# A change to a kernel

A Trainium2 kernel in raw Bass. Each change is traced through the code before it is run; then its result is given, and at the end why.

## The inputs

From the reference program:

~~~python
D_MODEL = 1024
BATCH = 1
SEQ = 256
DEPTH = 2
DEC_BATCH = 1
DEC_SEQ = 64
PAST_LEN = 256
CHUNK = 64
MLA_HEADS = 8
Q_RANK = 256
KV_RANK = 256
NOPE_DIM = 64
ROPE_DIM = 32
V_DIM = 64
ROPE_THETA = 10000.0
Q_BLOCK = 128
ATTN_SCALE = (NOPE_DIM + ROPE_DIM) ** -0.5
MLSTM_HEADS = 4
MLSTM_DH = 128
MLSTM_WIDTH = MLSTM_HEADS * MLSTM_DH
GMLP_GROUPS = 4
GMLP_DG = 128
GMLP_WIDTH = GMLP_GROUPS * GMLP_DG
GMLP_CHUNK = 128
BRANCH_WIDTH = 512
N_BRANCH = 3
N_EXPERTS = 16
N_GROUPS = 4
EXPERTS_PER_GROUP = N_EXPERTS // N_GROUPS
TOP_K = 2
D_EXPERT = 256
D_SHARED = 256
DN_ALPHA = (2 * DEPTH) ** 0.25
DN_BETA = (8 * DEPTH) ** -0.25
EPS = 1e-5
IN_SIZES = (Q_RANK, KV_RANK, ROPE_DIM, MLSTM_WIDTH, MLSTM_WIDTH, MLSTM_WIDTH,
            MLSTM_HEADS, MLSTM_HEADS, MLSTM_WIDTH, GMLP_WIDTH, GMLP_WIDTH, N_BRANCH * D_MODEL)
D_IN = sum(IN_SIZES)
FGATE_OFF = sum(IN_SIZES[:7])
kernel_name = 'streaming_hybrid_mla_mlstm_gmlp_moe'
~~~

The reference program's inputs, by name, type and shape:

~~~text
x_prompt: float32 [1, 256, 1024]
x_sample: float32 [1, 64, 1024]
cache_mla_ckv: float32 [2, 1, 256, 256]
cache_mla_krope: float32 [2, 1, 256, 32]
state_mlstm_c: float32 [2, 1, 4, 128, 128]
state_mlstm_n: float32 [2, 1, 4, 128]
state_mlstm_m: float32 [2, 1, 4]
w_in: float32 [2, 1024, 6696]
b_in: float32 [2, 6696]
q_norm_g: float32 [2, 256]
kv_norm_g: float32 [2, 256]
w_uq: float32 [2, 256, 768]
w_ukv: float32 [2, 256, 1024]
gmlp_ln_g: float32 [2, 512]
gmlp_ln_b: float32 [2, 512]
gmlp_ws: float32 [2, 4, 128, 128]
gmlp_bs: float32 [2, 4, 128]
w_branch: float32 [2, 3, 512, 1024]
w_out: float32 [2, 1024, 1024]
ln1_g: float32 [2, 1024]
ln1_b: float32 [2, 1024]
router_w: float32 [1024, 16]
router_b: float32 [16]
moe_w_gate: float32 [2, 16, 1024, 256]
moe_w_up: float32 [2, 16, 1024, 256]
moe_w_down: float32 [2, 16, 256, 1024]
shared_w_gate: float32 [2, 1024, 256]
shared_w_up: float32 [2, 1024, 256]
shared_w_down: float32 [2, 256, 1024]
ln2_g: float32 [2, 1024]
ln2_b: float32 [2, 1024]
~~~

## The kernel

This version passes the check below. Parts that the changes do not touch are left out, as marked.

~~~python
from contextlib import ExitStack
import concourse.bass as bass
import numpy as np
from concourse import mybir
F32, F16 = mybir.dt.float32, mybir.dt.float16
ALU = mybir.AluOpType
ACT = mybir.ActivationFunctionType
AXX = mybir.AxisListType.X
P = 128
DM, L = 1024, 2
TP, TS, PAST = 256, 64, 256
T = TP + TS
KD = DM // P
# ... lines 14 to 38 left out
LEAD = 3
# ... lines 40 to 45 left out
O0 = B0 + 12
U0 = O0 + KD
D0 = U0 + 4 * (EXPERTS + 1)
D1 = D0 + EXPERTS + 1
NB = D1 + EXPERTS + 1
assert D1 + EXPERTS + 1 == NB
def slot(l, n):
    return (l * NB + n) % SLOTS
C_FRONT, C_MLSTM, C_GATE = 0, 6, 22
C_QG, C_KVG, C_L1G, C_L1B, C_L2G, C_L2B, NPAR = 46, 48, 50, 58, 66, 74, 82
TILES = [(0, P), (P, P), (2 * P, TS)]
LN_EXP, EXP_TANH = "natural_log_exp_and_others", "exp_and_others"
class Signal:
    def __init__(self, ctx, nc, name, per, before=0):
        self.sem, self.per, self.before = ctx.enter_context(nc.semaphore(name)), per, before
    def value(self, layer, n):
        return layer * self.per + (n + self.before)
def build_trunk(nc, d):
    with ExitStack() as ctx:
        def sb(name, shape, dt=F32):
            return ctx.enter_context(nc.sbuf_tensor(name, shape, dt))
        def sig(name, per, before=0):
            return Signal(ctx, nc, name, per, before)
# ... lines 69 to 74 left out
        acc = sb("acc", [P, KD * T])
        ysq = sb("ysq", [P, 4, T])
# ... lines 77 to 118 left out
        ones_dm = sb("ones_dm", [P, P])
# ... lines 120 to 128 left out
        acc3 = acc[:, :].rearrange("p (n t) -> p n t", t=T)
# ... lines 130 to 166 left out
        k_att = [a[:, 0:4 * KEYS].rearrange("p (n t) -> p n t", t=KEYS) for a in (acc, arena_c)]
# ... lines 168 to 171 left out
        prob_t = ysq[:, :, :].rearrange("p a t -> p (a t)")[:, 0:6 * P].rearrange(
            "p (b i n) -> p b i n", b=2, i=3)
        mtmp = (gu, mo)
        mu = mu_var[:, 0:2 * T].rearrange("p (n t) -> p n t", t=T)
        var = mu_var[:, 2 * T:4 * T].rearrange("p (n t) -> p n t", t=T)
# ... lines 177 to 189 left out
        bank = [ctx.enter_context(nc.psum_tensor(f"bank{i}", [P, 512], F32)) for i in range(8)]
# ... lines 191 to 199 left out
        hi_done = sig("hi_done", NB)
        lo_done = sig("lo_done", NB)
        blk_done = sig("blk_done", NB)
# ... lines 203 to 257 left out
        o_lo = sig("o_lo", 4, 1)
        m_used = sig("m_used", 24, 4)
        m_hi = sig("m_hi", KD)
        m_lo = sig("m_lo", KD)
        acc_pre = sig("acc_pre", 2)
# ... lines 263 to 269 stand in the diff
        ln_var = sig("ln_var", 2)
        ln_std = sig("ln_std", 2)
        ln_t = sig("ln_t", 2 * KD)
        rw_h = sig("rw_h", 1)
        rw_l = sig("rw_l", 1)
# ... lines 275 to 300 left out
        gb_ps = sig("gb_ps", EXPERTS)
        u_tanh = sig("u_tanh", 2 * (EXPERTS + 1))
        u_free = sig("u_free", 2 * (EXPERTS + 1))
        u_prod = sig("u_prod", 2 * (EXPERTS + 1))
# ... lines 305 to 310 stand in the diff
            return a - 2 if a < 4 else a - 4
        def item_bank(i):
            return bank[(A0 + i) % 4]
        def item_done(l, hf, n):
# ... lines 315 to 334 left out
        def _(sp):
# ... lines 336 to 401 left out
            for n in range(SLOTS, L * NB):
# ... lines 403 to 405 left out
                if n % NB == U0 and n < NB * (L - 1):
                    layer_load(n // NB + 1)
                if n % NB == M0 + RAW + 2:
                    front_out(n // NB)
                if n % NB == M0 + RAW + 6:
                    key_rows(n // NB)
                if n % NB == A0 + RAW + 1:
                    query_rows(n // NB)
                if n % NB == A0 + RAW + 2:
                    key_rows_1(n // NB)
# ... lines 416 to 421 left out
        def _(pool):
            nc.gpsimd.memset(ones[:, :], 1.0).then_inc(consts_set.sem, 1)
            nc.gpsimd.memset(ones_dm[:, :], 1.0 / DM).then_inc(consts_set.sem, 1)
# ... lines 425 to 433 left out
        def _(act):
            A = nc.scalar.activation
            def hi_at(l, n):
                n += l * NB
                if n < L * NB:
                    act.wait_ge(loaded[n % RAW].sem, 16 * (n // RAW + 1))
                    if n >= SLOTS:
# ... lines 441 to 450 stand in the diff
                A(ln_r[:, :], var[:, 1, :], ACT.Exp, scale=-0.5).then_inc(ln_std.sem, 1)
                for c in range(KD):
                    act.wait_ge(ln_t.sem, ln_t.value(l, KD * k + c + 1))
                    if l == L - 1 and k == 1:
                        A(xT[:, c * T:(c + 1) * T], xT[:, c * T:(c + 1) * T], ACT.Identity,
                          bias=par_c[:, bias + c:bias + c + 1]).then_inc(x_hi.sem, 1)
                    else:
                        A(xhi[:, c, :], xT[:, c * T:(c + 1) * T], ACT.Identity,
                          bias=par_x[:, bias + c:bias + c + 1]).then_inc(x_hi.sem, 1)
            def square(l, k, c):
                act.wait_ge(y_done.sem, y_done.value(l, KD * k + c + 1))
                if c >= 4:
                    act.wait_ge(sq_sum.sem, sq_sum.value(l, (KD - 1) * k + max(1, c - 4)))
                A(ysq[:, c % 4, :], acc[:, c * T:(c + 1) * T], ACT.Square).then_inc(y_sq.sem, 1)
# ... lines 465 to 469 left out
            for n in range(LEAD + 1):
                hi_at(0, n)
            act.wait_ge(consts_set.sem, N_SET)
            act.wait_ge(par_in.sem, 16)
            for l in range(0, L):
                def hi_lead(g):
                    hi_at(l, g + LEAD)
                act.preload_act_table_set(LN_EXP)
# ... lines 478 to 491 left out
                for g in range(5):
                    hi_lead(g + 1)
                    act.wait_ge(blk_done.sem, blk_done.value(l, g + 1))
                    A(zf[:, g, :], bank[g % 4][:, 0:T], ACT.Identity, scale=UN,
                      bias=par_c[:, C_FRONT + g:C_FRONT + g + 1]).then_inc(z_ev.sem, 1)
                    if g == 1:
# ... lines 498 to 500 left out
                        A(r_f[:, 3, :], r_f[:, 2, :], ACT.Ln, bias=1.0).then_inc(f_ln.sem, 1)
# ... lines 502 to 505 left out
                    if g == 3:
                        act.wait_ge(z_ev.sem, z_ev.value(l, 3))
                        A(ysq[:, 0:2, :], zf[:, 1:3, :], ACT.Square).then_inc(sq_c.sem, 1)
                    if g == 4:
                        act.wait_ge(z_ev.sem, z_ev.value(l, 5))
                        A(ysq[:, 2:4, :], zf[:, 3:5, :], ACT.Square).then_inc(sq_c.sem, 1)
                for i in range(4):
                    if i < 3:
                        hi_lead(6 + i)
                    if l:
                        for c in range(2 * i, 2 * i + 2):
                            a = A(xT[:, c * T:(c + 1) * T], xT[:, c * T:(c + 1) * T], ACT.Identity,
                                  scale=1 / XS, bias=par[:, (l - 1) * NPAR + C_L2B + c:][:, 0:1])
                        if i == 3:
                            a.then_inc(x_res.sem, 1)
                    if i == 1:
                        for k in range(2):
                            act.wait_ge(rms_ps.sem, rms_ps.value(l, k + 1))
                            A(rstd[:, k, :], bank[4 + k][:, 0:T], ACT.Ln, scale=DM / RANK,
                              bias=eps_col[:, 0:1])
# ... lines 526 to 559 left out
                A(stat[:, :, 2:3], stat[:, :, 1:2], ACT.Sqrt, bias=eps_col[:, 0:1]).then_inc(gv_std.sem, 1)
                for h in range(0, MH):
                    g0 = h * MPER + M0
                    def evac(step, dst, func, par_t, col, scale=UN):
                        act.wait_ge(blk_done.sem, blk_done.value(l, g0 + (step + 1)))
                        A(dst, bank[(M0 + step) % 4][:, 0:T], func, scale=scale,
                          bias=par_t[:, bass.ds(col, 1)]).then_inc(z_ev.sem, 1)
                    def hi_m(step):
                        hi_at(l, g0 + (step + LEAD))
# ... lines 569 to 577 left out
                    for i, (t0, n) in enumerate(TILES):
                        a = A(dec_w[0:n, i, 0:n], mrow_m[0:n, bass.ds(h * T + t0, n)], ACT.Exp,
                              bias=cols[0:n, bass.ds(h + i * MH, 1)])
# ... lines 581 to 608 left out
                def hi_a(a):
                    hi_at(l, A0 + a + LEAD)
# ... lines 611 to 626 left out
                def gate_tanh(a):
                    j = gate_index(a)
                    act.wait_ge(blk_done.sem, blk_done.value(l, A0 + a + 1))
                    A(gates[:, (12 + j) * T:(13 + j) * T],
                      item_bank(11 + j if j < 2 else 22 + j)[:, 0:T], ACT.Tanh, scale=UN / 2,
                      bias=par_h[:, C_GATE + 12 + j:C_GATE + 13 + j]).then_inc(z_ev.sem, 1)
                def exps(u):
# ... lines 634 to 637 left out
                    if u % 3 < 2:
                        A(prob[:, u % 2, 0:P], b[:, 0:P], ACT.Exp, scale=ATT_SCALE,
                          bias=sm[:, 2:3], accum_out=sm[:, 4:5])
                        A(prob[:, u % 2, P:3 * P], b[:, P:3 * P], ACT.Exp, scale=ATT_SCALE,
                          bias=sm[:, 3:4], accum_out=sm[:, 5:6]).then_inc(p_exp.sem, 1)
                    else:
                        A(prob[:, u % 2, 0:T], b[:, 0:T], ACT.Exp, scale=ATT_SCALE,
                          bias=sm[:, 2:3], accum_out=sm[:, 4:5]).then_inc(p_exp.sem, 1)
# ... lines 646 to 686 left out
                out_hi(3)
                for k in range(0, 3):
                    for j in range(4):
                        hi_at(l, k * 4 + (B0 + j + LEAD))
                for c in range(KD):
# ... lines 692 to 708 stand in the diff
                def x_tokens(j):
                    for n in range(3 * j, 3 * j + 3):
                        act.wait_ge(xt_ps.sem, xt_ps.value(l, n + 1))
                        A(x_tok[:, n * 512:(n + 1) * 512], bank[4 + n % 3][:, :], ACT.Copy
                          ).then_inc(xt_ev.sem, 1)
# ... lines 714 to 717 left out
                hi_lead(U0 + 1)
                x_tokens(0)
                def shared_tanh(f):
                    act.wait_ge(blk_done.sem, blk_done.value(l, U0 + 2 * f + 1))
# ... lines 722 to 727 left out
                for j in range(1, 4):
                    x_tokens(j)
                    if j < 3:
                        hi_lead(U0 + 1 + j)
                for c in range(KD):
                    a = A(acc[:, c * T:(c + 1) * T], xT[:, c * T:(c + 1) * T], ACT.Identity,
                          scale=ALPHA / XS, bias=par_a[:, C_L1B + c:C_L1B + c + 1])
                a.then_inc(acc_pre.sem, 1)
# ... lines 736 to 739 left out
                def expert_hi(e, W, h0):
                    g0 = e * 4 + (U0 + 4)
                    for f in range(2):
                        hi_at(l, g0 + (2 * f + LEAD))
                        hi_at(l, g0 + (2 * f + 1 + LEAD))
# ... lines 745 to 753 left out
                with act.If(fits):
# ... lines 755 to 766 left out
                    hi_lead(U0 + 4)
                    for gg in range(0, GROUPS // 2):
                        for g2 in range(2):
# ... lines 770 to 772 left out
                            for qq in range(0, 2):
                                for e2 in range(2):
                                    e = gg * 8 + qq * 2 + (4 * g2 + e2)
                                    g0 = e * 4 + (U0 + 4)
                                    def hi_e(j):
                                        hi_at(l, g0 + (j + LEAD))
# ... lines 779 to 797 left out
                    for gg in range(0, GROUPS // 2):
                        for g2 in range(2):
                            for j in range(4):
                                n = D0 + 4 + 4 * g2 + j
                                hi_at(l, gg * 8 + n)
                            group_out(gg * 2 + g2, g2, 0)
                    for c in range(4):
                        square(l, 1, c)
                    for g in range(GROUPS):
                        for j in range(4):
# ... lines 808 to 817 stand in the diff
                    for s_, n in ((xg_ev, 20), (ot_ev, GROUPS), (yg_hi, 2 * GROUPS), (e_tanh, EXPERTS),
                                  (e_hi, EXPERTS)):
                        act.sem_inc(s_.sem, n)
                    gates_hi()
# ... lines 822 to 833 left out
                    hi_lead(D0)
                    for i in range(0, 4):
                        for j in range(4):
                            hi_at(l, i * 4 + (D0 + 1 + j + LEAD))
                    hi_lead(D1)
                    for c in range(4):
                        square(l, 1, c)
                    for i in range(0, 3):
                        for j in range(4):
                            hi_at(l, i * 4 + (D1 + 1 + j + LEAD))
# ... lines 844 to 849 stand in the diff
        @block.vector
        def _(dve):
            V = nc.vector
            def lo_at(l, n):
                n += l * NB
                if n < L * NB:
                    dve.wait_ge(hi_done.sem, n + 1)
# ... lines 857 to 874 stand in the diff
                                           ).then_inc(ln_t.sem, 1)
                def split(c):
                    dve.wait_ge(x_hi.sem, x_hi.value(l, KD * k + c + 1))
# ... lines 878 to 895 stand in the diff
            def residual(l, k, c, b):
# ... lines 897 to 912 stand in the diff
                V.tensor_tensor(var[:, 1, :], ysq[:, 0, :] if c == 1 else var[:, 1, :], ysq[:, c % 4, :],
                                ALU.add).then_inc(sq_sum.sem, 1)
            for c in range(KD):
                dve.wait_ge(x_hi.sem, c + 1)
                V.scalar_tensor_tensor(xlo[:, c, :], xT[:, c * T:(c + 1) * T], XS, xhi[:, c, :],
                                       ALU.mult, ALU.subtract).then_inc(x_split.sem, 1)
            for n in range(LEAD + 1):
                lo_at(0, n)
            dve.wait_ge(consts_set.sem, N_SET)
            for l in range(0, L):
                def lo_lead(g):
                    n = g + LEAD
                    lo_at(l, n)
                lo_lead(1)
# ... lines 927 to 931 left out
                lo_lead(2)
                lo_lead(3)
# ... lines 934 to 938 left out
                V.scalar_tensor_tensor(r_f[:, 0, :], r_f[:, 0, :], 0.0, r_f[:, 3, :], ALU.min,
                                       ALU.subtract)
# ... lines 941 to 943 left out
                V.tensor_tensor(r_a, zf[0:MH, 0, :], r_b, ALU.subtract)
                dve.drain()
                V.tensor_tensor_scan(r_m, scan_drop, r_a, 0.0, ALU.add, ALU.max)
                lo_lead(4)
                dve.wait_ge(c_hi.sem, c_hi.value(l, 1))
                V.scalar_tensor_tensor(kv_lo[:, :, 0:PAST], cache.rearrange("p (k t) -> p k t", k=2),
                                       XS, kv_hi[:, :, 0:PAST], ALU.mult, ALU.subtract
# ... lines 951 to 972 left out
                V.tensor_tensor(r_x[:, 2, :], r_x[:, 0, :], r_b, ALU.subtract)
# ... lines 974 to 976 left out
                lo_lead(5)
# ... lines 978 to 989 left out
                for i in range(4):
                    if i < 3:
                        lo_lead(6 + i)
# ... lines 993 to 1003 left out
                V.scalar_tensor_tensor(cq_lo[:, 0, :], znorm[:, 0, :], par_x[:, C_QG:C_QG + 1],
                                       cq_hi[:, 0, :], ALU.mult, ALU.subtract)
                V.scalar_tensor_tensor(cq_lo[:, 1, :], znorm[:, 1, :], par_x[:, C_QG + 1:C_QG + 2],
                                       cq_hi[:, 1, :], ALU.mult, ALU.subtract).then_inc(c_lo.sem, 1)
                dve.wait_ge(c_hi.sem, c_hi.value(l, 3))
                V.scalar_tensor_tensor(kv_lo[:, 0, PAST:KEYS], znorm[:, 2, :],
                                       par_x[:, C_KVG:C_KVG + 1], kv_hi[:, 0, PAST:KEYS], ALU.mult,
                                       ALU.subtract)
                V.scalar_tensor_tensor(kv_lo[:, 1, PAST:KEYS], znorm[:, 3, :],
                                       par_x[:, C_KVG + 1:C_KVG + 2], kv_hi[:, 1, PAST:KEYS], ALU.mult,
                                       ALU.subtract).then_inc(c_lo.sem, 1)
# ... lines 1015 to 1027 left out
                for h in range(0, MH):
                    g0 = h * MPER + M0
                    def lo_m(step):
                        lo_at(l, g0 + (step + LEAD))
# ... lines 1032 to 1093 left out
                    for i, (t0, n) in enumerate(TILES):
                        V.scalar_tensor_tensor(vg[0:n, i, :], gvt[0:n, i, bass.ds(h * P, P)],
                                               stat[0:n, i, 0:1], rows[0:n, bass.ds(h * P + 2 * GW, P)],
                                               ALU.subtract, ALU.mult)
# ... lines 1098 to 1129 left out
                    V.scalar_tensor_tensor(br_lo[:, bass.ds((h + 4) * T, T)], hout[:, :], XS / 2,
                                           br_hi[:, bass.ds((h + 4) * T, T)], ALU.mult, ALU.subtract
                                           ).then_inc(bc_lo.sem, 1)
                    dve.wait_ge(bc_hi.sem, bc_hi.value(l, h * 2 + 2))
                    V.scalar_tensor_tensor(br_lo[:, bass.ds((h + 8) * T, T)], gout[:, :], XS,
                                           br_hi[:, bass.ds((h + 8) * T, T)], ALU.mult, ALU.subtract
                                           ).then_inc(bc_lo.sem, 1)
                def lo_a(a):
                    lo_at(l, A0 + a + LEAD)
# ... lines 1139 to 1162 left out
                def out_lo(p):
                    dve.wait_ge(o_hi.sem, o_hi.value(l, p + 1))
                    V.scalar_tensor_tensor(br_lo[:, p * T:(p + 1) * T], bank[7][:, 0:T], XS,
                                           br_hi[:, p * T:(p + 1) * T], ALU.mult, ALU.subtract
# ... lines 1167 to 1209 left out
                for n, k in enumerate(BRANCHES):
                    for j in range(4):
                        lo_at(l, n * 4 + (B0 + j + LEAD))
                        dve.wait_ge(blk_done.sem, blk_done.value(l, n * 4 + (B0 + j + 1)))
                        dve.wait_ge(z_ev.sem, z_ev.value(l, 45 if n else 37))
                        for i in range(2):
                            c = 2 * j + i
                            if n == 0:
                                V.scalar_tensor_tensor(acc[:, c * T:(c + 1) * T],
# ... lines 1219 to 1224 left out
                                                   item_bank(34 + c)[:, 0:T], ALU.add, ALU.mult)
                            dve.drain()
                            V.tensor_tensor(acc[:, c * T:(c + 1) * T], acc[:, c * T:(c + 1) * T],
                                            mtmp[c % 2][:, :], ALU.add).then_inc(m_used.sem, 1)
                for c in range(KD):
# ... lines 1230 to 1248 stand in the diff
                S, SB, SM, EQ, KY, O1, O2 = range(1, 8)
                V.tensor_scalar(rt[:, S], rt[:, 0], 1.0, None, ALU.add)
                dve.drain()
                V.reciprocal(rt[:, S], rt[:, S])
                dve.drain()
# ... lines 1254 to 1292 left out
                lo_lead(U0 + 1)
# ... lines 1294 to 1321 left out
                def hidden(n, ready1, f, W, c0, gate):
# ... lines 1323 to 1330 left out
                    if gate is not None:
# ... lines 1332 to 1337 left out
                    scale = UN * UN * XS / (2 if gate is None else 2 * GS)
                    V.scalar_tensor_tensor(hlo[:, bass.ds(c0, W)], h2[:, 0:W], scale,
                                           hhi[:, bass.ds(c0, W)], ALU.mult, ALU.subtract
                                           ).then_inc(u_lo.sem, 1)
                dve.wait_ge(most_set.sem, most_set.value(l, 1))
                lo_lead(U0 + 2)
                dve.wait_ge(gt_h.sem, gt_h.value(l, 1))
                V.scalar_tensor_tensor(gt_lo[:, :, :], rt[:, 7], GS, gt_hi[:, :, :], ALU.mult,
                                       ALU.subtract).then_inc(gt_l.sem, 1)
                lo_lead(U0 + 3)
                def shared_lo():
                    for f in range(2):
                        hidden(f, U0 + (2 * f + 2), f, T, f * T, None)
                def expert_lo(e, W):
                    g0 = e * 4 + (U0 + 4)
                    for f in range(2):
                        lo_at(l, g0 + (2 * f + LEAD))
                        lo_at(l, g0 + (2 * f + 1 + LEAD))
                        hidden(e * 2 + (2 + f), g0 + (2 * f + 2), f, W, (e * 2 + f) * W + H0, e + 1)
                def half_out(hf):
                    dve.wait_ge(acc_pre.sem, acc_pre.value(l, 2))
# ... lines 1359 to 1362 left out
                with dve.If(fits):
                    shared_lo()
                    dve.wait_ge(g_hi.sem, g_hi.value(l, 1))
                    V.tensor_tensor(gate_lo[0:EXPERTS, :], bank[4][0:EXPERTS, :], gate_hi[0:EXPERTS, :],
                                    ALU.subtract).then_inc(g_lo.sem, 1)
                    lo_lead(U0 + 4)
# ... lines 1369 to 1371 left out
                    for ee in range(0, EXPERTS // 2):
                        for e2 in range(2):
                            e = ee * 2 + e2
                            g0 = e * 4 + (U0 + 4)
                            def lo_e(j):
                                lo_at(l, g0 + (j + LEAD))
# ... lines 1378 to 1394 left out
                            V.scalar_tensor_tensor(hlo[:, bass.ds(e * W2 + H0, W2)], h2[:, 0:W2],
                                                   UN * UN * XS / (2 * GS),
                                                   hhi[:, bass.ds(e * W2 + H0, W2)], ALU.mult,
                                                   ALU.subtract).then_inc(e_lo.sem, 1)
                    def group_out(g, g2, hf):
                        dve.wait_ge(yg_hi.sem, yg_hi.value(l, g + (4 * hf + 1)))
                        V.scalar_tensor_tensor(y_lo[:, bass.ds(g * 512, 512)],
                                               bank[(4, 2)[hf] + g2][:, :], UN * XS,
                                               y_hi[:, bass.ds(g * 512, 512)], ALU.mult, ALU.subtract
# ... lines 1404 to 1411 left out
                    for g in range(GROUPS):
                        for j in range(4):
                            lo_lead(D1 + 3 + 4 * g + j - LEAD)
                        group_out(g, g % 2, 1)
# ... lines 1416 to 1424 stand in the diff
                        dve.sem_inc(s_.sem, EXPERTS)
                    shared_lo()
                    dve.wait_ge(g_hi.sem, g_hi.value(l, 1))
                    V.tensor_tensor(gate_lo[0:EXPERTS, 0:T], gate32[:, :], gate_hi[0:EXPERTS, 0:T],
                                    ALU.subtract).then_inc(g_lo.sem, 1)
                    for e in range(0, EXPERTS):
                        expert_lo(e, T)
                    lo_lead(D0)
                    for i in range(0, 4):
                        for j in range(4):
                            lo_at(l, i * 4 + (D0 + 1 + j + LEAD))
                    lo_lead(D1)
                    dve.wait_ge(blk_done.sem, blk_done.value(l, D1))
                    half_out(0)
                    for i in range(0, 3):
                        for j in range(4):
                            lo_at(l, i * 4 + (D1 + 1 + j + LEAD))
                    for j in range(4):
                        lo_lead(D1 + 13 + j)
                    dve.wait_ge(blk_done.sem, blk_done.value(l, NB))
                    half_out(1)
                    lo_at(l, NB + LEAD)
                    ln_vector(l, 1, C_L2G, C_L2B)
        @block.tensor
        def _(pe):
            M = nc.tensor.matmul
            TR = nc.tensor.transpose
            def group(out, subs, s, rhs):
                n = 0
                for k, sub in enumerate(subs):
                    for w, part in ((whi, 0), (whi, 1), (wlo, 0)):
                        ins = M(out, w[:, s, sub * P:(sub + 1) * P], rhs(part, k), start=(n == 0),
# ... lines 1457 to 1466 left out
            def tok_block(l, n, s, b):
                ready(l, n)
                for i, (t0, m) in enumerate(TILES):
                    j = 0
                    for k in range(KD):
                        for x, w in ((xhi, whi), (xhi, wlo), (xlo, whi)):
                            ins = M(bank[b][0:m, i * P:(i + 1) * P], x[:, k, t0:t0 + m],
                                    w[:, s, k * P:(k + 1) * P], start=(j == 0), stop=(j == 3 * KD - 1))
                            j += 1
                ins.then_inc(blk_done.sem, 1)
            def unread(b, n):
# ... lines 1478 to 1493 stand in the diff
                        M(bank[b][:, 0:T], w[:, s, k * P:(k + 1) * P], xhi[:, k, :],
                          start=(k == 0 and w is whi), stop=False)
            def lo_passes(b, s, ready_x=None):
                for k in range(KD):
                    if ready_x is not None:
                        pe.wait_ge(x_split.sem, ready_x(k))
                    a = M(bank[b][:, 0:T], whi[:, s, k * P:(k + 1) * P], xlo[:, k, :], start=False,
# ... lines 1501 to 1503 left out
            for l in range(0, L):
                def z_wait(n):
                    pe.wait_ge(z_ev.sem, z_ev.value(l, n))
                for g in range(5):
# ... lines 1508 to 1523 left out
                    for k in range(KD):
                        pe.wait_ge(x_split.sem, x_split.value(l, k + 1 - KD))
                        for w, part in ((whi, 0), (whi, 1), (wlo, 0)):
                            a = M(bank[0][:, 0:T], w[:, 0, k * P:(k + 1) * P], x_rhs(part, k),
                                  start=(k == 0 and w is whi and part == 0),
                                  stop=(k == KD - 1 and w is wlo))
                    a.then_inc(blk_done.sem, 1)
                for i in range(4):
# ... lines 1532 to 1535 left out
                    if i == 0:
                        for k in range(2):
                            pe.wait_ge(sq_c.sem, sq_c.value(l, k + 1))
                            for c in range(2):
                                a = M(bank[4 + k][:, 0:T], ones_dm[:, :], ysq[:, 2 * k + c, :],
                                      start=(c == 0), stop=(c == 1))
                            a.then_inc(rms_ps.sem, 1)
                for h in range(0, MH):
                    g0 = h * MPER + M0
                    def zb(step, freed_z, freed_v=None):
                        pe.wait_ge(z_ev.sem, z_ev.value(l, h * 7 + freed_z - 1))
                        if freed_v is not None:
# ... lines 1548 to 1567 left out
                    for i, (t0, n) in enumerate(TILES):
                        a = M(bank[5][0:n, i * P:i * P + n], mk[:, t0:t0 + n], mq[:, t0:t0 + n],
# ... lines 1570 to 1575 left out
                    for c in range(NCH):
                        r0, b, o = CH * (c % 2), bank[6 + c % 2], (c // 2) * (DH + 1)
                        a = M(b[:, o:o + DH + 1], k_tok[r0:r0 + CH, c // 2, :],
# ... lines 1579 to 1584 left out
                    for i, (t0, n) in enumerate(TILES):
                        M(bank[4][:, t0:t0 + n], v_tok[0:n, i, :], att[0:n, i, 0:n], start=True, stop=False)
                        for c, st in ((1, 0), (2, 1), (3, 2), (4, 4)):
                            if t0 <= c * CH < t0 + n:
                                M(bank[4][:, c * CH:(c + 1) * CH], c_st[:, st, 0:DH],
                                  q_in[:, c * CH:(c + 1) * CH], start=False, stop=(c + 1) * CH == t0 + n)
                    pe.wait_ge(den_set.sem, den_set.value(l, h + 1))
                    M(bank[5][:, 0:T], ones[:, :], den_in[:, :], start=True, stop=True
# ... lines 1593 to 1596 left out
                    for i, (t0, n) in enumerate(TILES):
                        off = h * P
                        a = M(bank[6][:, t0:t0 + n], vg[0:n, i, :], ws_t[0:n, bass.ds(off, n)],
# ... lines 1600 to 1619 left out
                def vals(hf):
                    s1 = slot(l, A0 + 4 * hf + 1)
                    for n in range(3):
                        b = item(ITEM0[hf] + 8 + n)
                        for i in (2 * n, 2 * n + 1) if n < 2 else (4,):
                            m = P if i < 4 else TS
                            j = 0
                            for k in range(2):
                                for x, w in ((kv_hi, whi), (kv_hi, wlo), (kv_lo, whi)):
                                    a = M(b[0:m, (i % 2) * 2 * P:(i % 2 + 1) * 2 * P],
# ... lines 1630 to 1639 left out
                def scores(u):
# ... lines 1641 to 1653 left out
                    if r < 2:
                        hh = 2 * p + r
                        for q in range(2):
                            a = M(b[:, P * q:P * q + P * (q + 1)],
                                  q_att[0:KATT, hf, hh, P * q:P * (q + 1)],
                                  k_att[hf][0:KATT, hh, PAST:PAST + P * (q + 1)], start=True, stop=True)
                    else:
                        for r_ in range(2):
                            hh = 2 * p + r_
                            for o, k0, n in ((0, 0, PAST), (PAST, PAST + TP, TS)):
                                a = M(b[TS * r_:TS * (r_ + 1), o:o + n], q_att[0:KATT, hf, hh, TP:T],
# ... lines 1665 to 1675 left out
                def values(u):
# ... lines 1677 to 1682 left out
                    for r_ in ((r,) if r < 2 else (0, 1)):
                        vc = slice((2 * p + r_) * VD, (2 * p + r_ + 1) * VD)
                        o = bank[7][VD * r_:VD * (r_ + 1), :]
                        if r < 2:
                            M(o[:, 0:P], v_kv[:, hf, 2, vc], prob_t[:, u % 2, 0, :], start=True, stop=True)
                            M(o[:, P:2 * P], v_kv[:, hf, 2, vc], prob_t[:, u % 2, 1, :], start=True,
                              stop=False)
                            a = M(o[:, P:2 * P], v_kv[:, hf, 3, vc], prob_t[:, u % 2, 2, :],
                                  start=False, stop=True)
                        else:
                            qs = slice(TS * r_, TS * (r_ + 1))
                            for n, (kt, rows_) in enumerate(((0, P), (1, P), (4, TS))):
                                a = M(o[:, TP:T], v_kv[0:rows_, hf, kt, vc],
# ... lines 1696 to 1736 left out
                ready(l, O0 + 2)
                for k in range(KD):
                    pe.wait_ge(m_hi.sem, m_hi.value(l, k + 1))
                    for c in range(3):
                        for w in (whi, wlo):
                            M(out_bank(c)[:, 0:T], w[:, slot(l, O0 + c), k * P:(k + 1) * P],
                              mhi[:, k, :], start=(k == 0 and w is whi), stop=False)
                for c in range(3):
                    for k in range(KD):
                        if c == 0:
                            pe.wait_ge(m_lo.sem, m_lo.value(l, k + 1))
                        a = M(out_bank(c)[:, 0:T], whi[:, slot(l, O0 + c), k * P:(k + 1) * P],
                              mlo[:, k, :], start=False, stop=(k == KD - 1))
                    a.then_inc(blk_done.sem, 1)
                for c in range(3, KD):
                    ready(l, O0 + c)
                    if c == 7:
                        pe.wait_ge(y_done.sem, y_done.value(l, 4))
                    for k in range(KD):
                        for w, m in ((whi, mhi), (whi, mlo), (wlo, mhi)):
                            a = M(out_bank(c)[:, 0:T], w[:, slot(l, O0 + c), k * P:(k + 1) * P],
# ... lines 1758 to 1833 left out
                with pe.If(fits):
# ... lines 1835 to 1878 left out
                    def group_down(g, g2, hf):
# ... lines 1880 to 1883 left out
                        if hf:
                            pe.wait_ge(y_done.sem, y_done.value(l, KD + 4))
# ... lines 1886 to 1917 left out
                    pe.wait_ge(y_done.sem, y_done.value(l, KD + 2))
# ... lines 1919 to 1924 left out
                with pe.Else():
# ... lines 1926 to 1951 left out
                    pe.wait_ge(y_done.sem, y_done.value(l, KD + 2))
# ... lines 1953 to 2095 left out
~~~

## The check

Each version is built for the chip and then run in the instruction-level simulator with its race detector on. The run must end, and the outputs must be finite and agree with the reference within bounds. A version can fail by a data race, a semaphore race, a deadlock, NaN or inf, wrong values, a read of memory that it has not written, or a refusal by the build. The simulator fills memory that was never written with NaN and refuses most reads of bytes that still belong to an earlier tile. The race detector takes semaphore waits and drains, with what follows from them, as order. Queue order serves between TensorE's matmuls and transposes, except in the row-tile case below; on another engine it does not order a compute instruction's write after an earlier compute instruction's read, whatever the distance. It also counts as data races, when nothing orders them, two engines on one PSUM bank and 32-partition quadrant, reads included; two matmuls from different row tiles of one tiling mode into one bank and quadrant; and two Pool instructions in which different Q7 cores both read or both write the same 16 partitions, the cores being counted from each operand's start partition. A wait on an engine's compute instruction covers its earlier compute instructions. Most reads of SBUF or PSUM bytes last written under another tensor's name are refused, padding included.

## Change 1, to the kernel above

~~~diff
--- before.py
+++ after.py
@@ -263,7 +263,8 @@
         y_done = sig("y_done", 2 * KD)
         y_sq = sig("y_sq", 2 * KD)
         y_sum = sig("y_sum", 2)
-        sq_sum = sig("sq_sum", 2 * (KD - 1))
+        sq_sum = sig("sq_sum", 2 * (KD - 1) - 1)
+        ln_mean = sig("ln_mean", 2)
         ln_ps = sig("ln_ps", 2)
         ln_musq = sig("ln_musq", 2)
         x_res = sig("x_res", 1)
@@ -305,6 +306,8 @@
         u_hi = sig("u_hi", 2 * (EXPERTS + 1))
         u_lo = sig("u_lo", 2 * (EXPERTS + 1))
         N_CONST = 13
+        SUMMED = (KD - 2, 3)
+        MEAN_BANK, SQ_BANK = 6, (5, 7)
         def out_bank(c):
             return bank[4 + c if c < 3 else (O0 + c) % 4]
         def gate_index(a):
@@ -441,10 +444,11 @@
                         act.wait_ge(blk_done.sem, n + 1 - SLOTS)
                     A(whi[:, n % SLOTS, :], w32[:, n % RAW, :], ACT.Copy, scale=WS
                       ).then_inc(hi_done.sem, 1)
-            def ln_scalar(l, k, bias):
-                act.preload_act_table_set(LN_EXP)
-                act.wait_ge(ln_ps.sem, ln_ps.value(l, k + 1))
-                A(mu[:, 1, :], bank[4 + 2 * k][:, 0:T], ACT.Square).then_inc(ln_musq.sem, 1)
+            def ln_scalar(l, k, bias, between=None):
+                act.wait_ge(ln_mean.sem, ln_mean.value(l, k + 1))
+                A(mu[:, 1, :], bank[MEAN_BANK][:, 0:T], ACT.Square).then_inc(ln_musq.sem, 1)
+                if between is not None:
+                    between()
                 act.wait_ge(ln_var.sem, ln_var.value(l, k + 1))
                 A(var[:, 1, :], var[:, 0, :], ACT.Ln, bias=eps_col[:, 0:1])
                 act.drain()
@@ -692,17 +696,19 @@
                     act.wait_ge(m_used.sem, m_used.value(l, 17 + c))
                     A(mhi[:, c, :], acc[:, c * T:(c + 1) * T], ACT.Copy, scale=UN * XS / 2
                       ).then_inc(m_hi.sem, 1)
+                hi_lead(O0)
                 act.wait_ge(m_lo.sem, m_lo.value(l, KD))
                 if l:
                     act.wait_ge(x_res.sem, x_res.value(l - 1, 1))
                 A(acc[:, :], xT[:, :], ACT.Copy, scale=ALPHA).then_inc(acc_pre.sem, 1)
                 act.wait_ge(stored.sem, stored.value(l, 16 * (4 + 2 * MH)))
                 A(rw_hi[:, :, :], rw[:, :, :], ACT.Copy, scale=WS).then_inc(rw_h.sem, 1)
-                for c in range(KD):
-                    hi_lead(O0 + c)
+                for c in range(KD - 1):
+                    hi_lead(O0 + c + 1)
                     square(l, 0, c)
-                hi_lead(U0)
-                ln_scalar(l, 0, C_L1B)
+                act.preload_act_table_set(LN_EXP)
+                square(l, 0, KD - 1)
+                ln_scalar(l, 0, C_L1B, lambda: hi_lead(U0))
                 act.preload_act_table_set(EXP_TANH)
                 UPB = [(U0 + j) % 4 for j in range(4)]
                 UE = 2 * (EXPERTS + 1)
@@ -808,10 +814,10 @@
                             hi_lead(D1 + 3 + 4 * g + j - LEAD)
                         group_out(g, g % 2, 1)
                     hi_lead(NB - 1)
-                    hi_at(l, NB + LEAD)
+                    act.preload_act_table_set(LN_EXP)
                     for c in range(4, KD):
                         square(l, 1, c)
-                    ln_scalar(l, 1, C_L2B)
+                    ln_scalar(l, 1, C_L2B, lambda: hi_at(l, NB + LEAD))
                     act.sem_inc(u_tanh.sem, 2 * EXPERTS)
                     act.sem_inc(u_hi.sem, 2 * EXPERTS)
                 with act.Else():
@@ -844,6 +850,7 @@
                     for j in range(4):
                         hi_lead(D1 + 13 + j)
                     hi_at(l, NB + LEAD)
+                    act.preload_act_table_set(LN_EXP)
                     for c in range(4, KD):
                         square(l, 1, c)
                     ln_scalar(l, 1, C_L2B)
@@ -857,18 +864,12 @@
                     V.scalar_tensor_tensor(wlo[:, n % SLOTS, :], w32[:, n % RAW, :], WS,
                                            whi[:, n % SLOTS, :], ALU.mult, ALU.subtract
                                            ).then_inc(lo_done.sem, 1)
-            def ln_vector(l, k, gain, bias):
+            def ln_vector(l, k, gain, bias, between=None):
                 last = l == L - 1 and k == 1
                 par_g = par_c if last else par_x
-                dve.wait_ge(ln_musq.sem, ln_musq.value(l, k + 1))
-                V.tensor_tensor(var[:, 0, :], bank[5 + 2 * k][:, 0:T], mu[:, 1, :], ALU.subtract)
-                dve.drain()
-                V.tensor_scalar(var[:, 0, :], var[:, 0, :], 0.0, None, ALU.max).then_inc(ln_var.sem, 1)
-                V.tensor_copy(mu[:, 0, :], bank[4 + 2 * k][:, 0:T])
-                dve.drain()
                 def centred(c):
-                    V.tensor_tensor(acc[:, c * T:(c + 1) * T], acc[:, c * T:(c + 1) * T], mu[:, 0, :],
-                                    ALU.subtract)
+                    V.tensor_tensor(acc[:, c * T:(c + 1) * T], acc[:, c * T:(c + 1) * T],
+                                    bank[MEAN_BANK][:, 0:T], ALU.subtract)
                 def scaled(c):
                     V.scalar_tensor_tensor(xT[:, c * T:(c + 1) * T], acc[:, c * T:(c + 1) * T],
                                            par_g[:, gain + c:gain + c + 1], ln_r[:, :], ALU.mult, ALU.mult
@@ -878,18 +879,22 @@
                     V.scalar_tensor_tensor(xlo[:, c, :], xT[:, c * T:(c + 1) * T],
                                            par_x[:, bias + c:bias + c + 1], xhi[:, c, :],
                                            ALU.add, ALU.subtract).then_inc(x_split.sem, 1)
-                for c in range(5):
+                dve.wait_ge(ln_musq.sem, ln_musq.value(l, k + 1))
+                for c in range(2):
                     centred(c)
-                dve.drain()
+                dve.wait_ge(ln_ps.sem, ln_ps.value(l, k + 1))
+                V.tensor_tensor(var[:, 0, :], bank[SQ_BANK[k]][:, 0:T], mu[:, 1, :], ALU.subtract)
+                dve.drain()
+                V.tensor_scalar(var[:, 0, :], var[:, 0, :], 0.0, None, ALU.max).then_inc(ln_var.sem, 1)
+                if between is not None:
+                    between()
+                centred(2)
                 dve.wait_ge(ln_std.sem, ln_std.value(l, k + 1))
-                scaled(0)
-                scaled(1)
-                for c in range(2, 5):
+                for c in range(KD):
                     scaled(c)
-                    centred(c + 3)
-                dve.drain()
-                for c in range(5, KD):
-                    scaled(c)
+                    if c + 3 < KD:
+                        dve.drain()
+                        centred(c + 3)
                 if not last:
                     for c in range(KD):
                         split(c)
@@ -897,16 +902,23 @@
                 V.scalar_tensor_tensor(acc[:, c * T:(c + 1) * T], b[:, 0:T], UN,
                                        acc[:, c * T:(c + 1) * T], ALU.mult, ALU.add
                                        ).then_inc(y_done.sem, 1)
-                if c:
+                if 0 < c <= SUMMED[k]:
                     dve.drain()
                     a = V.tensor_tensor(var[:, 0, :], acc[:, 0:T] if c == 1 else var[:, 0, :],
                                         acc[:, c * T:(c + 1) * T], ALU.add)
-                if c == KD - 1:
-                    a.then_inc(y_sum.sem, 1)
-                if c > 1:
+                    if c == SUMMED[k]:
+                        a.then_inc(y_sum.sem, 1)
+                if k == 0 and c > 1:
                     add_square(l, k, c - 1)
-                if c == KD - 1:
+                if k == 0 and c == KD - 1:
                     add_square(l, k, c)
+                if k == 1 and c in (2, 3):
+                    add_square(l, k, c - 1)
+                if k == 1 and c == 3:
+                    add_square(l, k, c)
+                if k == 1 and c == KD - 1:
+                    for n in range(4, KD - 1):
+                        add_square(l, k, n)
             def add_square(l, k, c):
                 dve.wait_ge(y_sq.sem, y_sq.value(l, KD * k + c + 1))
                 dve.drain()
@@ -1230,19 +1242,20 @@
                     dve.wait_ge(m_hi.sem, m_hi.value(l, c + 1))
                     V.scalar_tensor_tensor(mlo[:, c, :], acc[:, c * T:(c + 1) * T], UN * XS / 2,
                                            mhi[:, c, :], ALU.mult, ALU.subtract).then_inc(m_lo.sem, 1)
+                lo_lead(O0)
                 V.memset(gate_hi, 0.0)
                 V.memset(gate_lo, 0.0)
                 V.memset(one_hot[:, GROUPS * 3 * CAP:], 0.0)
                 dve.wait_ge(rw_h.sem, rw_h.value(l, 1))
                 V.scalar_tensor_tensor(rw_lo[:, :, :], rw[:, :, :], WS, rw_hi[:, :, :], ALU.mult,
                                        ALU.subtract).then_inc(rw_l.sem, 1)
+                dve.wait_ge(acc_pre.sem, acc_pre.value(l, 1))
                 for c in range(KD):
-                    lo_lead(O0 + c)
-                    dve.wait_ge(acc_pre.sem, acc_pre.value(l, 1))
                     dve.wait_ge(blk_done.sem, blk_done.value(l, O0 + c + 1))
                     residual(l, 0, c, out_bank(c))
-                lo_lead(U0)
-                ln_vector(l, 0, C_L1G, C_L1B)
+                    if c < KD - 1:
+                        lo_lead(O0 + c + 1)
+                ln_vector(l, 0, C_L1G, C_L1B, lambda: lo_lead(U0))
                 UPB = [(U0 + j) % 4 for j in range(4)]
                 UE = 2 * (EXPERTS + 1)
                 dve.wait_ge(r_e.sem, r_e.value(l, 1))
@@ -1416,9 +1429,8 @@
                     for s_ in (u_free, u_prod, u_lo):
                         dve.sem_inc(s_.sem, 2 * EXPERTS)
                     half_out(1)
-                    lo_lead(NB - 1)
+                    ln_vector(l, 1, C_L2G, C_L2B, lambda: lo_lead(NB - 1))
                     lo_at(l, NB + LEAD)
-                    ln_vector(l, 1, C_L2G, C_L2B)
                 with dve.Else():
                     dve.sem_inc(yg_lo.sem, 2 * GROUPS)
                     for s_ in (e_free, e_prod, e_lo):
@@ -1478,16 +1490,22 @@
                 for _ in range(n):
                     M(bank[b][:, 0:T], mats16[:, 0, :], exp_sel[:, 0:T], start=True, stop=True)
             def stats(l, k):
+                pe.wait_ge(y_sum.sem, y_sum.value(l, k + 1))
+                M(bank[MEAN_BANK][:, 0:T], ones_dm[:, :], var[:, 0, :], start=True, stop=False)
+                for c in range(SUMMED[k] + 1, KD):
+                    pe.wait_ge(y_done.sem, y_done.value(l, KD * k + c + 1))
+                    a = M(bank[MEAN_BANK][:, 0:T], ones_dm[:, :], acc[:, c * T:(c + 1) * T], start=False,
+                          stop=(c == KD - 1))
+                a.then_inc(ln_mean.sem, 1)
                 if k:
-                    pe.wait_ge(y_done.sem, y_done.value(l, KD + 4))
-                unread((6, 2)[k], 19)
-                pe.wait_ge(y_sum.sem, y_sum.value(l, k + 1))
-                M(bank[4 + 2 * k][:, 0:T], ones_dm[:, :], var[:, 0, :], start=True, stop=True)
-                pe.wait_ge(sq_sum.sem, sq_sum.value(l, (k + 1) * (KD - 1)))
-                M(bank[5 + 2 * k][:, 0:T], ones_dm[:, :], var[:, 1, :], start=True, stop=True
+                    pe.wait_ge(y_sq.sem, y_sq.value(l, 2 * KD))
+                    M(bank[SQ_BANK[k]][:, 0:T], ones_dm[:, :], ysq[:, (KD - 1) % 4, :], start=True,
+                      stop=False)
+                pe.wait_ge(sq_sum.sem, sq_sum.value(l, (KD - 1, 2 * (KD - 1) - 1)[k]))
+                M(bank[SQ_BANK[k]][:, 0:T], ones_dm[:, :], var[:, 1, :], start=(k == 0), stop=True
                   ).then_inc(ln_ps.sem, 1)
                 if l < L - 1 or k == 0:
-                    unread((6, 2)[k], 24)
+                    unread((4, 2)[k], (14, 16)[k])
             def hi_passes(places, k):
                 for b, s in places:
                     for w in (whi, wlo):
~~~

### Trace

1. Hunks in order.
- Signals: `sq_sum` per layer drops to 13; `ln_mean` is new, 2 per layer.
- Constants: `SUMMED = (6, 3)`, `MEAN_BANK` 6, `SQ_BANK` (5, 7).
- `ln_scalar`: waits `ln_mean`, squares bank 6 into `mu[:, 1]`, runs an optional `between`; the table preload moves to the callers.
- ACT, k=0: `hi_lead(O0)` comes before the `m_lo` wait, later leads shift by one, and `hi_lead(U0)` becomes `between`.
- ACT, k=1, both branches: preload moved; in the fits branch `hi_at(l, NB + LEAD)` becomes `between`.
- `ln_vector`: the copy to `mu[:, 0]` is gone, `centred` reads bank 6, and the centred/scaled/drain order is new.
- `residual`: sums stop at `SUMMED[k]`; for k=1 some squares are added at other residuals, and square 7 no longer.
- DVE callers: weight-split leads are shifted.
- `stats`: the mean is accumulated from `var[:, 0]` and `acc` chunks; for k=1 the squares come from `ysq[:, 3]` plus `var[:, 1]`; the `unread` banks and counts change.

2. Does the `sq_sum` count match 13? For k=0, c=2..7 add squares 1..6 and c=7 also adds 7, giving 7. For k=1, c=2 adds 1, c=3 adds 2 and 3, and c=7 adds 4, 5, 6, giving 6. The total is 13, and `stats` waits for 7 and 13. The `square` waits for k=1 are 8, 8, 9, 10 at c=4..7, reached by the adds of 1, 2 and 3, which come before residual 4. Slot `ysq[:, 3]` is rewritten by square 7 after count 10, which is add 3, its reader. The counts hold.

3. `ln_mean` is incremented once per `stats`, and the ACT wait is `value(l, k + 1)`: 1, 2, then 3, 4. `y_sum` is incremented at c=6 for k=0 and c=3 for k=1, once each. No wait is left short.

4. Can the new waits form a cycle? PE's mean needs only residuals. ACT does square 7, then waits `ln_mean`. For k=1, DVE's residual 7 waits `y_sq` 13 to 15, supplied by squares 4..6, which need `y_done` only up to that residual and counts 8 and 9. PE waits `y_sq` 16, supplied by square 7. The k=0 leads run O0, O0+1 through O0+7, then U0 on both engines, each index once and in order. ACT's `between` needs loads and finished blocks; DVE's `between` comes before the `ln_std` wait. In the fits branch, DVE's `lo_at(l, NB + LEAD)` now follows `ln_vector`, which does not wait on the next layer's matmuls. The printed lines show no cycle.

5. Are the new operands legal? `centred` has one SBUF and one PSUM input, which the Trainium skill's PSUM page allows for VectorE. The mean matmuls read fp32 SBUF `acc` and `ones_dm` on 128 partitions and write T=320 columns, inside one bank. For k=1, bank 7 gets `start=True` from `ysq[:, 3]`, then `start=False` from `var[:, 1]`: one group. `Square` ran under `LN_EXP` before.

6. Is bank 6 safe for k=0? `out_bank(2)` is bank 6. Its reader, residual 2, comes before `y_sum` at c=6, on which PE waits. Bank 5 (residual 1) is covered the same way, and bank 4 for `unread` too. ACT reads bank 6 before incrementing `ln_musq`, and DVE waits for that before `centred(0)`, so their reads do not overlap. Bank 6 is next used by the `xt_ps` transposes; their PE waits are left out.

7. Is bank 6 safe for k=1? The first mean matmul now needs only residual 3. The banks of residuals 4..7 are inside `half_out`, whose body is left out. If one of them were bank 6, the write would clash; the printed lines do not settle it.

8. Is the in-place write of `acc` safe against other readers? PE's reads end before `ln_mean`, ACT's square 7 precedes its mean square in the queue and a wait on the latter covers it, and `centred` follows `ln_musq`. DVE's own sums reading `acc` precede `y_sum`, so the chain through PE and ACT orders them too. `var[:, 0]` is rewritten after `ln_ps`, which follows PE's read. These close.

9. `ln_vector`'s own chain: does each `scaled(c)` have order after `centred(c)`? `centred(0)` and `centred(1)` are issued first, and the `dve.drain()` after the variance subtract covers them. `centred(2)` follows `ln_var`. The loop is:
`scaled(c)`; `if c + 3 < KD: dve.drain(); centred(c + 3)`, with KD=8.
- c=0: `scaled(0)`, drain (covers `centred(2)`), `centred(3)`.
- c=1: `scaled(1)`, drain (covers 3), `centred(4)`.
- c=2: `scaled(2)`, drain (covers 4), `centred(5)`.
- c=3: `scaled(3)`, drain (covers 5), `centred(6)`.
- c=4: `scaled(4)`, drain (covers 6), `centred(7)`.
- c=5: 8 < 8 is false; `scaled(5)` alone.
- c=6: `scaled(6)` alone.
- c=7: `scaled(7)` reads `acc[:, 7*T:8*T]`, written by `centred(7)`.
No drain follows `centred(7)`.

10. Does anything else order that pair? Between them stand only `scaled(5)` and `scaled(6)`, which increment `ln_t` and wait for nothing. The `ln_std` wait is before the loop, `x_hi` waits come in `split` after it, and `centred` increments no semaphore. The removed code had a `dve.drain()` just before `for c in range(5, KD): scaled(c)`; that drain covered `centred(7)`, and nothing stands in its place.

11. Could queue distance save it? The Trainium skill's VectorE page says that a DVE read after write with no semaphore is not made safe by the per-op pipeline flush. It reports that an intervening op removed the stale data in its measurement, so wrong values on silicon are unlikely here. The detector is a different matter: it takes waits and drains as order, and between compute instructions of one engine grants queue order only to TensorE's matmuls and transposes, the row-tile case apart. The kernel elsewhere waits at a distance too: at g=3, ACT waits `z_ev.value(l, 3)` for its own write of `zf[:, 2]`, although the evacuation of `zf[:, 3]` stands between. Distance is therefore not a printed source of order.

12. Weighing. The missing order between `centred(7)` and `scaled(7)` occurs in every `ln_vector` call, first at layer 0, k=0, on every schedule and whatever branch `fits` takes. Bank 6 at k=1 is only possible and comes later, and it would also be a race. Values, counts and progress look right otherwise. The forecast is a data race on `acc` chunk 7 within the Vector engine; the remaining doubt is whether the detector lets two intervening instructions stand for order.

Verdict before the run: it fails with a data race (chance of passing: 17 in 100).

### Result

The version failed with a data race.

~~~text
RaceCondition: Single-core race (core 0)
READ(acc) without proper synchronization with prior op WRITE(acc) which is DVE instruction #474, but this READ is only synchronized with DVE instructions through #473.
Prior Instruction I-5143 : DVE TensorTensor out=[dt.float32@acc_set+2240:[[2560, 128], [1, 320]]] in=[dt.float32@acc_set+2240:[[2560, 128], [1, 320]], dt.float32@bank6_set:[[512, 128], [1, 320]]] op=AluOpType.subtract 
Current Instruction I-5146 : DVE TensorScalarPtr out=[dt.float32@xT_set+2240:[[2560, 128], [1, 320]]] in=[dt.float32@acc_set+2240:[[2560, 128], [1, 320]], dt.float32@par_x_set+57:[[82, 128], [1, 1]], dt.float32@q_in_set:[[320, 128], [1, 320]]] op0=AluOpType.mult reverse0=False op1=AluOpType.mult reverse1=False apply_transpose=False is_tensor_scalar_addr=False is_scalar_tensor_tensor=True is_tensor_tensor_scan=False negate_second_output=False  update:S[ln_t]++1
~~~

## Trying a fix

Steps 9 and 10 found it. I-5143 subtracts `bank6` from `acc` at 2240 = 7 × 320, so it is `centred(7)`; I-5146 is `scaled(7)`, with `par_x` 57 = `C_L1G` + 7. The read is ordered only through #473; a drain after #474 must precede it.

~~~diff
--- before.py
+++ after.py
@@ -893,6 +893,7 @@
                 for c in range(KD):
                     scaled(c)
+                    if c + 3 <= KD:
+                        dve.drain()
                     if c + 3 < KD:
-                        dve.drain()
                         centred(c + 3)
                 if not last:
~~~

At c=5 the loop now drains after `scaled(5)`, which covers `centred(7)` before `scaled(7)`; the earlier iterations keep their drains, and both calls of `ln_vector` share the loop. No count or space changes. The remaining risk is a hidden second fault: bank 6 at k=1, where the banks of `half_out` are left out, or the left-out waits before the `xt_ps` transposes. A pass is likely. Chance of passing: 83 in 100.

The patched version passed the check.

The run confirms that the patch cures the fault under the check; the patched version was not run on a chip. It adds the one missing drain, after `scaled(5)`.

"must precede it" is too strong, since a semaphore wait could also serve. "both calls of `ln_vector`" is wrong: three calls are printed, two of them for k=1. The run does not show which `fits` branch it took.

## Why change 1 failed

The deciding rule comes from the check: only waits and drains, with what follows from them, order a Vector instruction's read after an earlier write, and queue order does not.

On a chip the harm is unlikely: the Trainium skill's VectorE page reports stale reads for consecutive instructions and says that one intervening DVE op removed them. Here there are two. That is a measurement and not a guarantee, and no chip run was made of this kernel (not run).

The trace in hindsight. Steps 9 and 10 decided it. Step 12's open doubt, whether two intervening instructions count as order, is settled by the message: they do not.

Step 7 rested on the left-out body of `half_out`. The patched version keeps the same use of bank 6, and its run reports no clash there, for the `fits` branch that ran. Steps 4 and 6 also leaned on left-out waits, and the passing run agrees with both to the same extent.

To carry over. When a software-pipelined loop is folded into one with its drain inside the producer's condition, unroll the tail and check that a drain or wait follows the last produced chunk before its consumer.
